# A change to a kernel

A Trainium2 kernel in Tile for eight cores. Each change is traced through the code before it is run; then its result is given, and at the end why.

## The inputs

From the reference program:

~~~python
D_MODEL = 1024
BATCH = 1
SEQ = 1024
DEPTH = 2
CHUNK = 64
N_META = 16
N_MIXERS = 2
EPS = 1e-6
GLA_HEADS = 4
GLA_KEY = D_MODEL // 2
GLA_DK = GLA_KEY // GLA_HEADS
GLA_DV = D_MODEL // GLA_HEADS
GLA_GATE_RANK = 16
GLA_TAU = 16.0
GLA_IN = 2 * GLA_KEY + 2 * D_MODEL
ATT_HEADS = 8
ATT_HEAD_DIM = D_MODEL // ATT_HEADS
KV_LATENT = 256
IDX_HEADS = 8
IDX_DIM = 64
TOPK_MAX = 256
Q_BLOCK = 128
DSA_IN = ATT_HEADS * ATT_HEAD_DIM + KV_LATENT + IDX_HEADS * IDX_DIM + IDX_DIM + IDX_HEADS
REL_BUCKETS = 32
REL_MAX_DIST = 128
D_FF = -(-(8 * D_MODEL) // (3 * 256)) * 256
N_GLA = (DEPTH + 1) // 2
N_DSA = DEPTH // 2
kernel_name = "hybrid_gla_dsa_streaming_trunk"
_drawn_inputs = setup_float32
def setup_float32(seed: int = 0) -> dict:
    key = jax.random.key(0)
    ks = jax.random.split(key, 20)
    nrm = lambda k, shape, fan_in: jax.random.normal(k, shape, jnp.float32) * fan_in ** -0.5
    gain = lambda k, shape: 1.0 + 0.05 * jax.random.normal(k, shape, jnp.float32)
    return {
        "x": jax.random.normal(ks[0], (BATCH, SEQ, D_MODEL), jnp.float32),
        "meta": jax.random.normal(ks[1], (N_META, D_MODEL), jnp.float32),
        "norm_mix": gain(ks[2], (DEPTH, D_MODEL)),
        "norm_ffn": gain(ks[3], (DEPTH, D_MODEL)),
        "norm_final": gain(ks[4], (D_MODEL,)),
        "gla_w_in": nrm(ks[5], (N_GLA, D_MODEL, GLA_IN), D_MODEL),
        "gla_w_a1": nrm(ks[6], (N_GLA, D_MODEL, GLA_GATE_RANK), D_MODEL),
        "gla_w_a2": nrm(ks[7], (N_GLA, GLA_GATE_RANK, GLA_KEY), GLA_GATE_RANK),
        "gla_b_a": 0.1 * jax.random.normal(ks[8], (N_GLA, GLA_KEY), jnp.float32),
        "gla_g_out": gain(ks[9], (N_GLA, D_MODEL)),
        "gla_w_out": nrm(ks[10], (N_GLA, D_MODEL, D_MODEL), D_MODEL),
        "dsa_w_in": nrm(ks[11], (N_DSA, D_MODEL, DSA_IN), D_MODEL),
        "dsa_g_kv": gain(ks[12], (N_DSA, KV_LATENT)),
        "dsa_w_uk": nrm(ks[13], (N_DSA, ATT_HEADS, KV_LATENT, ATT_HEAD_DIM), KV_LATENT),
        "dsa_w_uv": nrm(ks[14], (N_DSA, ATT_HEADS, KV_LATENT, ATT_HEAD_DIM), KV_LATENT),
        "dsa_w_out": nrm(ks[15], (N_DSA, ATT_HEADS * ATT_HEAD_DIM, D_MODEL), ATT_HEADS * ATT_HEAD_DIM),
        "rel_bias": 0.5 * jax.random.normal(ks[16], (REL_BUCKETS, ATT_HEADS), jnp.float32),
        "ffn_w_in": nrm(ks[17], (DEPTH, D_MODEL, 2 * D_FF), D_MODEL),
        "ffn_w_out": nrm(ks[18], (DEPTH, D_FF, D_MODEL), D_FF),
    }
def setup_float32(seed=0):
    import zlib
    import numpy as np
    out = dict(_drawn_inputs(seed))
    spreads = {}
    factors = {'dsa_g_kv': 6.639}
    for name, (base, spread) in spreads.items():
        noise = np.random.default_rng([zlib.crc32(name.encode()), seed]).standard_normal(out[name].shape)
        drawn = base * np.exp(spread * noise) if base else spread * noise
        out[name] = __import__('jax').numpy.asarray(drawn.astype(out[name].dtype))
    for name, factor in factors.items():
        out[name] = (out[name] * factor).astype(out[name].dtype)
    return out
def setup_inputs():
    return {k: jnp.asarray(v).astype(jnp.bfloat16) for k, v in setup_float32(0).items()}
~~~

## The kernel

This version passes the check below. Parts that the changes do not touch are left out, as marked.

~~~python
import ml_dtypes
import numpy as np
import concourse.bass as bass
import concourse.tile as tile
from concourse import mybir
from concourse.replica_groups import get_cc_xor_peer_info
F32 = mybir.dt.float32
F32R = mybir.dt.float32r
BF = mybir.dt.bfloat16
F16 = mybir.dt.float16
AF = mybir.ActivationFunctionType
ALU = mybir.AluOpType
AX = mybir.AxisListType
D = 1024
# ... lines 15 to 17 left out
BIG = 1.0e18
# ... lines 19 to 55 left out
def kernel(tc, ins, outs):
    nc = tc.nc
    V, S, G, T, Y = nc.vector, nc.scalar, nc.gpsimd, nc.tensor, nc.sync
# ... lines 59 to 66 left out
    vhd = V.partition_id() // 2
    gpid = G.partition_id()
# ... lines 69 to 71 left out
    with contextlib.ExitStack() as top:
# ... lines 73 to 75 left out
        dram = top.enter_context(tc.tile_pool(name="dram", bufs=1, space=bass.MemoryType.DRAM))
# ... lines 77 to 81 left out
        def refine(pool, y, m, shape, tg):
            t = pool.tile(shape, F32, name="nt" + tg)
            V.tensor_tensor(t[:], y, y, ALU.mult)
            V.scalar_tensor_tensor(t[:], t[:], -0.5, m, ALU.mult, ALU.mult)
            V.scalar_tensor_tensor(y, t[:], 1.5, y, ALU.add, ALU.mult)
# ... lines 87 to 89 left out
        qch, is_a, is_b = percore[:, 0:1], percore[:, 1:2], percore[:, 2:3]
        identb = ctile([128, 128], BF, "identb")
        identh = ctile([128, 128], F16, "identh")
# ... lines 93 to 101 left out
        for i in range(8):
            G.memset(io8[:, i : i + 1], 255.0 - i)
        hT = wk.tile([128, 8, 2, 66], F32, name="hT")
        with contextlib.ExitStack() as st:
# ... lines 106 to 110 left out
            for t in range(4):
                Y.dma_start(out=xr[:, t, :], in_=x[0, bass.ds(half * 512 + t * 128, 128), :])
# ... lines 113 to 118 left out
            G.dma_start(out=gv2[0:16, :], in_=ins["norm_ffn"].rearrange("a (k p) -> (a k) p", p=128))
            G.dma_start(out=gv2[16:18, :], in_=ins["dsa_g_kv"].rearrange("a (k p) -> (a k) p", p=128))
            G.dma_start(out=gv2[18:20, :], in_=ins["gla_g_out"].rearrange("a (k p) -> (a k) p", p=128))
            w3 = ins["gla_w_in"][0].rearrange("(k p) c -> p k c", p=128)
            wkv = pa.tile([128, 8, 400], BF, name="wkv")
            for b in range(2):
                sl = slice(4 * b, 4 * b + 4)
                Y.dma_start(out=wkv[:, sl, 0:128], in_=w3[:, sl, bass.ds(hd * 128 + 512, 128)])
                Y.dma_start(out=wkv[:, sl, 128:384], in_=w3[:, sl, bass.ds(hd * 256 + 1024, 256)])
# ... lines 128 to 132 left out
            G.dma_start(out=wa2[0:16, :], in_=ins["gla_w_a2"][0])
            G.dma_start(out=wa2[16:17, :], in_=ins["gla_b_a"][:, :])
# ... lines 135 to 138 left out
            G.dma_start(out=rb[:], in_=ins["rel_bias"][:, :])
            G.dma_start(out=ohs[:], in_=oh_d[:, :])
            wq = pa.tile([128, 8, 128], BF, name="wq")
            wr = pa.tile([128, 8, 256], BF, name="wr")
            Y.dma_start(out=wq[:], in_=w3[:, :, bass.ds(hd * 128, 128)])
            Y.dma_start(out=percore[:], in_=per_d[bass.ds(pid, 1), :, :].rearrange("a p c -> (a p) c"))
            Y.dma_start(out=wr[:], in_=w3[:, :, bass.ds(hd * 256 + 2048, 256)])
            xo = pa.tile([128, D], BF, name="xo")
            mo = pa.tile([2, D], BF, name="mo")
            Y.dma_start(out=xo[0:64, :], in_=x[0, bass.ds(pid * 64, 64), :])
            Y.dma_start(out=xo[64:128, :], in_=x[0, bass.ds(pid * 64 + 512, 64), :])
            Y.dma_start(out=mo[:], in_=meta[bass.ds(pid * 2, 2), :])
# ... lines 151 to 153 left out
            V.tensor_copy(identh[:], ident)
# ... lines 155 to 164 left out
            V.tensor_copy(pick[:, 0:1], pick[:, bass.ds(vhd * 2, 1)])
# ... lines 166 to 202 left out
            def square(t):
                n, src = (128, xr[:, t, :]) if t < 4 else (16, mr[:])
                junk = pa2.tile([128, D], F32, name="junk", tag="junk")
                S.activation(junk[0:n, :], src, AF.Square, accum_out=ss[0:n, t : t + 1])
            for ko in range(8):
                tp = ps.tile([128, 528], BF, name="tp", **(dict(tag=f"kv{ko % 4}") if ko % 4 > 1 else dict(tag="a", bufs=2)))
# ... lines 209 to 213 left out
                S.activation(hh[:, ko, :], tp[:], AF.Copy, scale=gT[:, ko : ko + 1])
                V.scalar_tensor_tensor(hl[:, ko, :], tp[:], gT[:, ko : ko + 1], hh[:, ko, :], ALU.mult, ALU.subtract)
# ... lines 216 to 229 left out
            V.tensor_scalar(ms[:], ss[:], 1.0 / D, EPS, ALU.mult, ALU.add)
            S.activation(rs[:], ms[:], AF.Ln)
            S.activation(rs[:], rs[:], AF.Exp, scale=-0.5)
# ... lines 233 to 254 left out
            def v_rows(t):
                S.activation(vsb[:, t, :], kvp[t][:, 128:384], AF.Copy, scale=rs2[:, t : t + 1])
# ... lines 257 to 273 left out
            V.tensor_reduce(msum[0:16, 0, :], mmp[0:16, 0].rearrange("p a w -> p w a"), AX.X, ALU.add)
# ... lines 275 to 280 left out
            for b in range(2):
                V.tensor_scalar(na[:, H[b]], zp[:, H[b]], 0.0, None, ALU.max)
                V.scalar_tensor_tensor(na[:, H[b]], zp[:, H[b]], 0.0, na[:, H[b]], ALU.min, ALU.subtract)
                S.activation(na[:, H[b]], na[:, H[b]], AF.Exp)
# ... lines 285 to 291 left out
            for b in range(2):
                S.activation(na[:, H[b]], na[:, H[b]], AF.Ln, bias=1.0)
            V.tensor_scalar(nm[:], zm[:], 0.0, None, ALU.max)
            V.scalar_tensor_tensor(nm[:], zm[:], 0.0, nm[:], ALU.min, ALU.subtract)
            for b in range(2):
                V.scalar_tensor_tensor(gsb[:, H[b]], zp[:, H[b]], 0.0, na[:, H[b]], ALU.min, ALU.subtract)
            S.activation(nm[:], nm[:], AF.Exp)
            S.activation(nm[:], nm[:], AF.Ln, bias=1.0)
            V.scalar_tensor_tensor(gm[:], zm[:], 0.0, nm[:], ALU.min, ALU.subtract)
# ... lines 301 to 307 left out
            for b in range(2):
                q_mm(b)
                T.matmul(rcp[:, H[b]], umat, gsb[:, H[b]], start=True, stop=True)
                S.activation(
                    ee[:, 2 * b : 2 * b + 2, :].rearrange("p a b -> p (a b)"), rcp[:, H[b]], AF.Exp, scale=1.0 / 16.0
# ... lines 313 to 327 left out
            V.tensor_reduce(msum[:, 1:7, :], mmp[:, 1:7].rearrange("p s a w -> p s w a"), AX.X, ALU.add)
# ... lines 329 to 333 left out
            S.activation(dec[:], totp[:], AF.Exp, scale=1.0 / 16.0)
# ... lines 335 to 338 left out
            smeta = pa.tile([128, 256], F32, name="smeta")
# ... lines 340 to 342 left out
            for c in range(8):
# ... lines 344 to 346 left out
                if c == 0:
                    V.tensor_copy(loc[:, 0, :], kvo)
                    G.tensor_copy(cum[:, 0:1], dec[:, 0:1])
                else:
                    V.scalar_tensor_tensor(state[c], state[c - 1], dec[:, c : c + 1], kvo, ALU.mult, ALU.add)
                    G.tensor_tensor(cum[:, c : c + 1], cum[:, c - 1 : c], dec[:, c : c + 1], ALU.mult)
                if c in (1, 3, 5):
                    q_mm(3 + c // 2)
                if c == 1:
                    rcm = ps.tile([128, 16], F32, name="rcm", tag="a", bufs=2)
                    T.matmul(rcm[:], gm[:], umat[0:16, 0:16], start=True, stop=True)
                    S.activation(kdm[:], rcm[:], AF.Exp, scale=1.0 / 16.0)
# ... lines 359 to 364 left out
                if c == 5:
                    smp = ps.tile([128, 256], F32, name="smp", tag="a", bufs=2)
                    T.matmul(smp[:], mrow[:, 0:128], mrow[:, 128:384], start=True, stop=True)
                    S.copy(smeta[:], smp[:])
            for ko in (6, 7):
                q_mm(ko)
            G.tensor_copy(sfin[:, 256:257], cum[:, 7:8])
            sall = pa.tile([128, 8, 257], F32, name="sall")
            with tc.collective(replica_groups=GROUPS, shared_outs=[sall[:]], sems=1) as cc:
                inc = cc.remote_dma_broadcast_einops(sall[:], sfin[:], remote_sem=cc.sems[0], repeat="R p f -> S p R f")
                cc.wait_inc(cc.sems[0], inc, acquire=[sall[:]])
# ... lines 376 to 384 left out
                o = ps.tile([128, 256], F32, name="rp", tag="m", bufs=2)
                for ko in range(8):
                    for src in (hh, hl):
                        T.matmul(
                            o[:],
                            src[:, ko, t * 128 : (t + 1) * 128],
                            wr[:, ko, :],
                            start=ko == 0 and src is hh,
                            stop=ko == 7 and src is hl,
                        )
                return o
            def r_gate(t, o):
                S.activation(srg[:, t, :], o[:], AF.Silu, scale=rs[:, t : t + 1])
            def residual(k2):
                tp = ps.tile([128, 2, 132], BF, name="tpo", tag="a", bufs=2)
                for k in range(2):
                    ko = 2 * k2 + k
                    T.transpose(tp[:, k, 0:128], xo[:, ko * 128 : (ko + 1) * 128], identb[:])
                    T.transpose(tp[:, k, 128:130], mo[:, ko * 128 : (ko + 1) * 128], identb[0:2, 0:2])
                S.copy(hT[:, 2 * k2 : 2 * k2 + 2, :, 0:64], tp[:, :, 0:128].rearrange("p k (a b) -> p k a b", a=2))
                for a in range(2):
                    V.tensor_copy(hT[:, 2 * k2 : 2 * k2 + 2, a, 64:66], tp[:, :, 128:130])
            rp0 = r_mm(0)
            comb = pa.tile([128, 8, 2, 2, 66], F16, name="comb")
            omp = ps.tile([128, 2, 16], F32, name="omp", tag="a", bufs=2)
            for e in range(2):
                T.matmul(omp[:, e, :], smeta[:, e * 128 : (e + 1) * 128], qm[:], start=True, stop=True)
            omr = pa.tile([128, 2, 16], F32, name="omr")
            omq = pa.tile([128, 2, 16], F32, name="omq")
# ... lines 414 to 419 stand in the diff
                T.matmul(
                    op[c // 2][p0 : p0 + 64, :],
                    qT[:, c * 64 : (c + 1) * 64],
                    state[c],
                    start=True,
                    stop=False,
                    skip_group_check=True,
                )
                if c == 3:
                    osp = ps.tile([128, 16], F32, name="osp", tag="a", bufs=2)
                    for e in range(2):
                        T.matmul(osp[:], onesf[:], omq[:, e, :], start=e == 0, stop=e == 1)
                    mm = pa.tile([128, 16], F32, name="mm")
                    my = pa.tile([128, 1, 16], F32, name="my")
                    V.tensor_scalar(mm[:], osp[:], 1.0 / 256.0, EPS, ALU.mult, ALU.add)
                    S.activation(my[:, 0, :], mm[:], AF.Ln)
# ... lines 436 to 447 stand in the diff
            oy = pa.tile([128, 4], F32, name="oy")
            ot = pa.tile([128, 4], F32, name="ot")
            ojk = pa.tile([128, 256], F32, name="ojk")
            for t in range(4):
                T.matmul(
                    op[t][:], qc[:, t * 128 : (t + 1) * 128], sin[:], start=False, stop=True, skip_group_check=True
                )
                S.activation(ojk[:], op[t][:], AF.Square, accum_out=oss[:, t : t + 1])
            gps2 = ps.tile([128, 20], BF, name="gps2", tag="a", bufs=2)
            T.transpose(gps2[:], gv2[:], identb[0:20, 0:20])
            V.tensor_copy(gT[:, 16:36], gps2[:])
            V.tensor_tensor(om[:], oss[:], rs2n[:, 0:4], ALU.mult)
            S.activation(oy[:], om[:], AF.Ln, bias=epsc[:, 0:1])
            S.activation(oy[:], oy[:], AF.Exp, scale=-0.5)
            act_set("silu_and_others")
            V.tensor_scalar(om[:], om[:], EPS, None, ALU.add)
            V.tensor_tensor(ot[:], oy[:], oy[:], ALU.mult)
            V.tensor_tensor(oy[:], oy[:], rs[:, 0:4], ALU.mult)
            V.scalar_tensor_tensor(ot[:], ot[:], -0.5, om[:], ALU.mult, ALU.mult)
            V.scalar_tensor_tensor(oy[:], ot[:], 1.5, oy[:], ALU.add, ALU.mult)
            def head_gate(t):
                f = pa2.tile([128, 256], F32, name="ogf", tag="ogf", bufs=4)
                V.scalar_tensor_tensor(f[:], op[t][:], oy[:, t : t + 1], srg[:, t, :], ALU.mult, ALU.mult)
                return f
            def flip(t, f):
                tpc = []
                for e in range(2):
                    o = ps.tile([128, 128], F32, name="tpc", **(dict(tag="a", bufs=2) if e else dict(tag=f"kv{t}")))
                    T.transpose(o[:], f[:, e * 128 : (e + 1) * 128], ident)
                    tpc.append(o[:].rearrange("p (s w) -> p s w", w=64))
                for e in range(2):
                    S.activation(comb[:, 2 * t : 2 * t + 2, 0, e, 0:64], tpc[e], AF.Copy, scale=gT[:, 34 + e : 35 + e])
                for e in range(2):
                    hi, lo = [comb[:, 2 * t : 2 * t + 2, a, e, 0:64] for a in range(2)]
                    V.scalar_tensor_tensor(lo, tpc[e], gT[:, 34 + e : 35 + e], hi, ALU.mult, ALU.subtract)
# ... lines 483 to 496 left out
            for e in range(2):
# ... lines 498 to 501 left out
                V.scalar_tensor_tensor(lo, src, g, hi, ALU.mult, ALU.subtract)
# ... lines 503 to 508 left out
            for c in range(5):
                tb = ps.tile([8, 416], F32, name="tb", **(dict(tag="m", bufs=2) if c < 2 else dict(tag=f"kv{c - 2}")))
# ... lines 511 to 515 left out
            G.dma_start(out=tabd[:], in_=tabs[:])
            ogr = wk.tile([128, 8, 264], F16, name="ogr", tag="oh")
# ... lines 518 to 533 left out
        kc = pw2.tile([128, 1040], F32, name="kc")
        bias = pw1.tile([128, 8, 1040], BF, name="bias")
        ukT = pw1.tile([128, 8, 2, 128], BF, name="ukT")
        def load_dsa():
            for r in range(2):
                Y.dma_start(out=wkd[:, :, r * 64 : r * 64 + 64], in_=src[:, :, 1792:1856])
            Y.dma_start(out=wd[:, :, 1280:1864], in_=src[:, :, 1280:1864])
            Y.dma_start(out=wd[:, :, 0:1280], in_=src[:, :, 0:1280])
            Y.dma_start(out=uk[:], in_=ins["dsa_w_uk"][0].rearrange("h (e p) d -> p h e d", p=128))
            Y.dma_start(out=uv[:], in_=ins["dsa_w_uv"][0].rearrange("h (e p) d -> p h e d", p=128))
            Y.dma_start(out=kc[:], in_=kc_d[0:1, :].to_broadcast([128, 1040]))
        def acc_banks(ps, nm):
            t = [ps.tile([128, 512], F32, name=f"{nm}{b}", tag=f"acc{b}") for b in range(3)]
            return t, [
                t[b][:, 0 : n * 132].rearrange("p (a w) -> p a w", a=n) for b, n in enumerate((3, 3, 2))
            ]
        pbc = contextlib.ExitStack()
        psbc = pbc.enter_context(tc.psum_pool(name="psBC", bufs=1))
        accBt, accB = acc_banks(psbc, "accB")
        rv = ogr[:].rearrange("p r (a e w) -> p r a e w", a=2, e=2)
        for m in range(8):
            o = accBt[m // 3][:, (m % 3) * 132 : (m % 3) * 132 + 132]
            for kk in range(8):
                for a in range(2):
                    T.matmul(
                        o,
                        wgo[:, kk, m * 128 : (m + 1) * 128],
                        rv[:, 2 * (kk // 2) : 2 * (kk // 2) + 2, a, kk % 2, :],
                        start=kk == 0 and a == 0,
# ... lines 563 to 569 stand in the diff
            for b, (k0, k1) in enumerate(((0, 3), (3, 6), (6, 8))):
                n = k1 - k0
                if add is not None:
                    V.tensor_tensor(src[:, k0:k1, :], src[:, k0:k1, :], add[b], ALU.add)
                S.activation(sq[:, k0:k1, :], src[:, k0:k1, :], AF.Square)
                G.tensor_tensor(
                    hg[:, k0:k1, :],
                    src[:, k0:k1, :],
                    gT[:, gcol + k0 : gcol + k1].unsqueeze(2).to_broadcast([128, n, ntok]),
                    ALU.mult,
                )
                for k in range(k0, k1):
                    T.matmul(sp[:], onesr[:], sq[:, k, :], start=k == 0, stop=k == 7)
            y = pool.tile([128, ntok], F32, name="y" + tg)
            m = pool.tile([128, ntok], F32, name="m" + tg)
            S.activation(y[:], sp[:], AF.Ln, bias=epsc[:, 0:1], scale=1.0 / D)
            S.activation(y[:], y[:], AF.Exp, scale=-0.5)
            if precise:
                V.tensor_scalar(m[:], sp[:], 1.0 / D, EPS, ALU.mult, ALU.add)
                refine(pool, y[:], m[:], [128, ntok], tg)
            yb = y[:].unsqueeze(1).to_broadcast([128, 2, ntok])
            for k2 in range(4):
                sl = slice(2 * k2, 2 * k2 + 2)
                if precise:
                    V.tensor_tensor(hg[:, sl, :], hg[:, sl, :], yb, ALU.mult)
                    S.copy(hi_out[:, sl, :], hg[:, sl, :])
                    G.tensor_tensor(lo_out[:, sl, :], hg[:, sl, :], hi_out[:, sl, :], ALU.subtract)
# ... lines 597 to 603 stand in the diff
            for b, (k0, k1) in enumerate(((0, 3), (3, 6), (6, 8))):
                n = k1 - k0
                V.tensor_tensor(src[:, k0:k1, :], src[:, k0:k1, :], add[b], ALU.add)
                V.tensor_tensor(
                    hg[:, k0:k1, :],
                    src[:, k0:k1, :],
                    gT[:, gcol + k0 : gcol + k1].unsqueeze(2).to_broadcast([128, n, 132]),
                    ALU.mult,
                )
                S.copy(hi[:, k0:k1, :], hg[:, k0:k1, :])
                S.activation(sq[:, k0:k1, :], src[:, k0:k1, :], AF.Square)
                (G if b < 2 else V).tensor_tensor(lo[:, k0:k1, :], hg[:, k0:k1, :], hi[:, k0:k1, :], ALU.subtract)
            for k in range(8):
                T.matmul(sp[:], onesr[:], sq[:, k, :], start=k == 0, stop=k == 7)
            y = pool.tile([128, 132], F32, name="y" + tg)
            m = pool.tile([128, 132], F32, name="m" + tg)
            S.activation(y[:], sp[:], AF.Ln, bias=epsc[:, 0:1], scale=1.0 / D)
            S.activation(y[:], y[:], AF.Exp, scale=-0.5)
            V.tensor_scalar(m[:], sp[:], 1.0 / D, EPS, ALU.mult, ALU.add)
            refine(pool, y[:], m[:], [128, 132], tg)
            return y, hg
        def ffn_load(i, j, pool=ffp):
            w = pool.tile([128, 8, 2, 256], BF, name="fw", tag="fw")
            src = ins["ffn_w_in"][i].rearrange("(k p) c -> p k c", p=128)
            Y.dma_start(out=w[:, :, 0, :], in_=src[:, :, j * 256 : (j + 1) * 256])
            Y.dma_start(out=w[:, :, 1, :], in_=src[:, :, FF + j * 256 : FF + (j + 1) * 256])
            w2 = pool.tile([128, 2, D], BF, name="fw2", tag="fw2")
            Y.dma_start(
                out=w2[:], in_=ins["ffn_w_out"][i, j * 256 : (j + 1) * 256, :].rearrange("(a p) c -> p a c", p=128)
# ... lines 633 to 641 left out
        ) as ps:
            hh = pc.tile([128, 8, 132], BF, name="hhc")
            hl = pc.tile([128, 8, 132], F16, name="hlc")
# ... lines 645 to 648 left out
            def down(j, hi, lo):
                w2 = fl[j][1]
                for a in range(2):
                    for m in range(8):
                        b = m // 3
                        o = accCt[b][:, (m % 3) * 132 : (m % 3) * 132 + 132]
                        for src in (hi, lo):
# ... lines 656 to 663 left out
                            started.add(b)
            def tables():
                for blk in range(2):
                    off = (960 - 512 * blk) - gpid * 64
                    for c0, w, d in ((0, 1024, 16), (1024, 16, 0)):
                        win = tabd[:, bass.ds(off + d, w + 63)]
                        srcb = bass.AP(
                            tensor=win.tensor, offset=win.offset, ap=[[1, 64], [2080, 8], [1, w]]
                        )
                        G.dma_start(out=bias[blk * 64 : blk * 64 + 64, :, c0 : c0 + w], in_=srcb)
# ... lines 674 to 679 left out
            for j in range(11):
# ... lines 681 to 694 left out
                up = pc2.tile([128, 2, 132], F32, name="up", tag="up")
                V.tensor_tensor(sg[:], gu[0][:], yb, ALU.mult)
                S.activation(sg[:], sg[:], AF.Silu)
                V.tensor_tensor(up[:], gu[1][:], yb, ALU.mult)
                V.tensor_tensor(sg[:], sg[:], up[:], ALU.mult)
                ahi = pc2.tile([128, 2, 132], F16, name="ahi", tag="ahi")
                alo = pc2.tile([128, 2, 132], BF, name="alo", tag="alo")
                S.copy(ahi[:], sg[:])
                V.tensor_tensor(alo[:], sg[:], ahi[:], ALU.subtract)
                pend.append((j, ahi, alo))
                if j == 1:
                    tables()
                if len(pend) > 1:
                    down(*pend.pop(0))
            act_set(LNEXP)
            down(*pend.pop(0))
        oT = wk.tile([128, 8, 128], F16, name="oT")
        wdo = cst.tile([128, 8, D], BF, name="wdo", tag="wo")
        Y.dma_start(out=wdo[:], in_=ins["dsa_w_out"][0].rearrange("(k p) c -> p k c", p=128))
        PIECES = ((0, 512, 0, 64), (512, 512, 66, 64), (1024, 16, 64, 2))
        with contextlib.ExitStack() as st:
            pd = st.enter_context(tc.sbuf_pool(name="pd", bufs=1))
            pdr = tc.alloc_tile_pool(name="pdr", bufs=1, side="right")
            hh = pdr.tile([128, 8, 132], BF, name="hhd")
            hl = pdr.tile([128, 8, 132], F16, name="hld")
            hn = pdr.tile([128, 8, 132], F16, name="hnd")
            hv = [t[:].rearrange("p k (a b) -> p k a b", a=2)[:, :, :, 0:64] for t in (hh, hl, hn)]
            kall = pdr.tile([128, 8, 264], F16, name="kall")
# ... lines 723 to 729 stand in the diff
            pjs = contextlib.ExitStack()
            psJ = pjs.enter_context(tc.psum_pool(name="psJ", bufs=1, side="right"))
            qa = pd.tile([128, 4, 128], F16, name="qa")
            qb = pd.tile([128, 4, 128], F16, name="qb")
            def idx_mm(qp, j, i):
                for ko in range(8):
                    T.matmul(
                        qp[:],
                        wd[:, ko, 1280 + j * 128 : 1408 + j * 128],
                        hv[i][:, ko],
                        start=ko == 0 and i == 0,
                        stop=ko == 7 and i == 1,
                    )
            def idx_new():
                return psJ.tile([128, 2, 64], F32, name="qpi", tag="pj", bufs=2)
            def idx_out(j, qp):
                qf = pd.tile([128, 2, 64], F32, name="qf", tag="qf", bufs=2)
                V.tensor_tensor(qf[:], qp[:], y[:].rearrange("p (a b) -> p a b", a=2)[:, :, 0:64], ALU.mult)
                qpf = qf[:].rearrange("p a b -> p (a b)")
                S.copy(qa[0:64, j, :], qpf[0:64, :])
                S.copy(qb[64:128, j, :], qpf[64:128, :])
                V.tensor_tensor(qa[64:128, j, :], qpf[0:64, :], qa[0:64, j, :], ALU.subtract)
                V.tensor_tensor(qb[0:64, j, :], qpf[64:128, :], qb[64:128, j, :], ALU.subtract)
            pdn = contextlib.ExitStack()
            ps = pdn.enter_context(tc.psum_pool(name="psN", bufs=1))
            pdn.enter_context(
                tc.manual_schedule(
                    engines={mybir.EngineType.PE, mybir.EngineType.Activation, mybir.EngineType.DVE}
                )
            )
            wp2 = ps.tile([128, 512], F32, name="wp2")
# ... lines 761 to 768 stand in the diff
            ty = pd.tile([128, 132], F32, name="tyd")
            banks = [(0, 3), (3, 6), (6, 8)]
            for b, (k0, k1) in enumerate(banks):
                V.tensor_tensor(hT2[:, k0:k1, :], hT2[:, k0:k1, :], accC[b], ALU.add)
                S.activation(sq[:, k0:k1, :], hT2[:, k0:k1, :], AF.Square)
                if b == 0:
                    keep_warm(2)
                for k in range(k0, k1):
                    T.matmul(sp[:], onesr[:], sq[:, k, :], start=k == 0, stop=k == 7)
            def hi_part(b):
                k0, k1 = banks[b]
                S.copy(hh[:, k0:k1, :], hg[:, k0:k1, :])
            def lo_part(b, e):
                k0, k1 = banks[b]
                e.tensor_tensor(hl[:, k0:k1, :], hg[:, k0:k1, :], hh[:, k0:k1, :], ALU.subtract)
            for b, (k0, k1) in enumerate(banks):
                gb = gT[:, 8 + k0 : 8 + k1].unsqueeze(2).to_broadcast([128, k1 - k0, 132])
                V.tensor_tensor(hg[:, k0:k1, :], hT2[:, k0:k1, :], gb, ALU.mult)
            for b in range(3):
                hi_part(b)
            S.activation(y[:], sp[:], AF.Ln, bias=epsc[:, 0:1], scale=1.0 / D)
            S.activation(y[:], y[:], AF.Exp, scale=-0.5)
            lo_part(0, G)
            lo_part(1, V)
            lo_part(2, V)
            V.tensor_scalar(my[:], sp[:], 1.0 / D, EPS, ALU.mult, ALU.add)
            V.tensor_tensor(ty[:], y[:], y[:], ALU.mult)
            V.scalar_tensor_tensor(ty[:], ty[:], -0.5, my[:], ALU.mult, ALU.mult)
            V.scalar_tensor_tensor(y[:], ty[:], 1.5, y[:], ALU.add, ALU.mult)
# ... lines 798 to 812 left out
            ks = pd.tile([128, 2, 132], F16, name="ks")
            ky = pd.tile([128, 132], F32, name="ky")
            V.tensor_tensor(ky[:], kp[:], y[:], ALU.mult)
            S.copy(ks[:, 0, :], ky[:])
            V.tensor_tensor(ks[:, 1, :], ky[:], ks[:, 0, :], ALU.subtract)
# ... lines 818 to 822 left out
            for k2 in range(4):
                sl = slice(2 * k2, 2 * k2 + 2)
                V.tensor_tensor(
                    hn[:, sl, :], hg[:, sl, :], y[:].unsqueeze(1).to_broadcast([128, 2, 132]), ALU.mult
# ... lines 827 to 829 left out
            V.tensor_scalar(negm[:], kc[:], qch, -BIG, ALU.is_gt, ALU.mult)
# ... lines 831 to 834 left out
            ):
# ... lines 836 to 851 left out
                ws = pd.tile([128, 8], F32, name="ws")
                V.tensor_scalar(ws[:], wp[:], 8.0**-0.5 * 0.125 * 2.0**-40, None, ALU.mult)
# ... lines 854 to 863 left out
                csq = pd.tile([128, 2, 132], F32R, name="csq")
                S.activation(csq[:], cpz[:], AF.Square)
                def send_latent():
# ... lines 867 to 869 left out
                    cy = pd.tile([128, 132], F32, name="cy")
                    S.activation(cy[:], cps[:], AF.Ln, bias=epsc[:, 0:1], scale=1.0 / 256.0)
                    S.activation(cy[:], cy[:], AF.Exp, scale=-0.5)
                    cs = pd.tile([128, 2, 132], F16, name="cs")
                    for e in range(2):
                        V.scalar_tensor_tensor(
                            cs[:, e, :], cpz[:, e, :], gT[:, 32 + e : 33 + e], cy[:], ALU.mult, ALU.mult
                        )
                    with tc.collective(replica_groups=GROUPS, shared_outs=[call[:]], sems=1) as cc:
                        inc = cc.remote_dma_broadcast_einops(
                            call[:], cs[:].rearrange("p a w -> p (a w)"), remote_sem=cc.sems[0], repeat="R p f -> S p R f"
                        )
                        cc.wait_inc(cc.sems[0], inc, acquire=[call[:]])
                kv5 = kall[:].rearrange("p r (a w) -> p r a w", a=2)
                for h in range(8):
                    spp = ps.tile([128, 1040], F32, name="spp", tag="sc", bufs=2, padded_shape=[128, 1536])
                    j = h // 2
                    for c0, n, w0, ww in PIECES:
                        T.matmul(
                            spp[:, c0 : c0 + n],
                            (qa, qb)[h % 2][:, j, :],
                            kv5[:, :, 0, w0 : w0 + ww],
                            start=True,
                            stop=False,
                        )
                        T.matmul(
                            spp[:, c0 : c0 + n],
                            (qa, qb)[h % 2][:, j, :],
                            kv5[:, :, 1, w0 : w0 + ww],
# ... lines 899 to 930 stand in the diff
                    for ko in range(8):
                        T.matmul(
                            qp[:], wd[:, ko, h * 128 : (h + 1) * 128], hv[2][:, ko], start=ko == 0, stop=ko == 7
                        )
                    S.copy(qs[:, h, :], qp[:].rearrange("p a b -> p (a b)"))
                scale_scores()
                for h in range(8):
                    qp = psJ.tile([128, 2, 128], F32, name="qpl", tag="pj", bufs=2)
                    for e in range(2):
                        T.matmul(qp[:, e, :], ukT[:, h, e, :], qs[:, h, :], start=True, stop=True)
                    S.activation(qlat[:, :, h, :], qp[:], AF.Copy, scale=128.0**-0.5)
                pdr.release()
                pw2.release()
                pl = st.enter_context(tc.sbuf_pool(name="pl", bufs=1, side="right", reuse_waits="tile"))
                lg = pl.tile([128, 8, 1040], F32, name="lg")
                prs = [pl.tile([128, 1152], F16, name=f"pr{i}") for i in range(3)]
                for pr in prs:
                    G.memset(pr[:, 1040:1152], 0.0)
                mid = [pd.tile([128, 3], F32, name=f"mid{i}") for i in range(2)]
                V.memset(mid[0][:, 0:1], 0.125)
                cnts = pd.tile([128, NR], F32, name="cnts")
                cj = pd.tile([128, 1040], F16, name="cj")
                for i in range(NR):
                    m, m2 = mid[i % 2], mid[(i + 1) % 2]
                    step = 0.25 * 0.5 ** (i + 2)
                    last = step if i == NR - 1 else 0.0
                    G.tensor_scalar(m[:, 1:2], m[:, 0:1], last - step, None, ALU.add)
                    G.tensor_scalar(m[:, 2:3], m[:, 0:1], last + step, None, ALU.add)
# ... lines 959 to 968 stand in the diff
                cnt = pd.tile([128, 1], F32, name="cnt")
                V.tensor_scalar(low[:], cnts[:], 0.0, -1.0e6, ALU.is_ge, ALU.mult)
                V.tensor_tensor_reduce(low[:], low[:], cnts[:], 1.0, -255.5, ALU.add, ALU.max, accum_out=cnt[:])
                V.tensor_scalar(cnt[:], cnt[:], 255.5, 248.0, ALU.add, ALU.max)
                eq = pd.tile([128, 8], F32, name="eq")
# ... lines 974 to 980 stand in the diff
                        for e in range(2):
                            T.matmul(
                                lp[:, c0 : c0 + n],
                                qlat[:, e, h, :],
                                cv5[:, :, e, w0 : w0 + ww],
                                start=e == 0,
                                stop=False,
                            )
                        T.matmul(lp[:, c0 : c0 + n], jb[:], bias[:, h, c0 : c0 + n], start=False, stop=True)
                    S.copy(lg[:, h, :], lp[:])
                cmeta = pd.tile([128, 2, 16], F16, name="cmeta")
                for e in range(2):
                    G.tensor_copy(cmeta[:, e, :].rearrange("p (r w) -> p r w", r=8), cv5[:, :, e, 64:66])
                for b in range(3):
                    kts = range(4 * b, min(4 * b + 4, 9))
                    n = 128 if b < 2 else 16
                    tpc = psJ.tile([128, 4, 2, 128], F16, name="tpk", tag="pj", bufs=2)
                    for e in range(2):
                        if b == 2:
                            T.transpose(tpc[0:16, 0, e, :], cmeta[:, e, :], identh[:])
                            continue
                        for r in range(8):
                            p0 = (r % 2) * 64
                            T.transpose(
                                tpc[p0 : p0 + 64, r // 2, e, :], cv5[:, r, e, 66 * b : 66 * b + 64], identh[:]
                            )
                    S.copy(crow[0:n, 4 * b : 4 * b + len(kts)], tpc[0:n, 0 : len(kts)])
            pjs.close()
            with tc.psum_pool(name="psE", bufs=2) as ps, tc.sbuf_pool(name="pe2", bufs=2) as pe2, tc.manual_schedule(
# ... lines 1010 to 1030 stand in the diff
                    for b in range(3):
                        kts = range(4 * b, min(4 * b + 4, 9))
                        pt = ps.tile([128, 4, 128], F32, name="pt", tag="pt", bufs=6)
                        for kt in kts:
                            T.matmul(
                                pt[:, kt - 4 * b, :], pr[:, kt * 128 : kt * 128 + 128], dg[:], start=True, stop=True
                            )
                        (V.tensor_copy if b == 0 else S.copy)(
                            pts[:, 4 * b : 4 * b + len(kts), :], pt[:, 0 : len(kts), :]
                        )
                    return pts
                def mix(h, pts):
                    up = ps.tile([128, 2, 128], F32, name="upE", tag="up", bufs=1)
                    for e in range(2):
                        for kt in range(9):
                            T.matmul(up[:, e, :], crow[:, kt, e, :], pts[:, kt, :], start=kt == 0, stop=kt == 8)
                    ul = pe2.tile([128, 2, 128], F16, name="ul", tag="ul")
                    S.copy(ul[:], up[:])
                    return ul
                def head(h, ul):
                    ov = ps.tile([128, 128], F32, name="ov", tag="ov", bufs=1)
                    for e in range(2):
                        T.matmul(ov[:], uv[:, h, e, :], ul[:, e, :], start=e == 0, stop=e == 1)
                    V.tensor_copy(oT[:, h, :], ov[:])
                s = [soft(0), soft(1)]
                d = [diag(*s[0])]
                s.append(soft(2))
                tt = turn(0, *d[0])
                d.append(diag(*s[1]))
# ... lines 1060 to 1074 left out
        with contextlib.ExitStack() as st:
# ... lines 1076 to 1080 left out
            for b in range(2):
# ... lines 1082 to 1092 left out
                V.tensor_tensor(
# ... lines 1094 to 1096 left out
                    ALU.add,
                )
            hh = pg.tile([128, 8, 128], F16, name="hhg")
# ... lines 1100 to 1109 left out
            G.memset(oall[:], 0.0)
# ... lines 1111 to 1143 left out
            hg = pg.tile([128, D], F32, name="hgf")
# ... lines 1145 to 1147 left out
            for n in range(2):
# ... lines 1149 to 1153 left out
                V.tensor_tensor(hrow[:, half_n], hrow[:, half_n], acc[n][:], ALU.add)
                S.activation(fsq[:, half_n], hrow[:, half_n], AF.Square, accum_out=fs[:, n : n + 1])
                (V, G)[n].tensor_tensor(hg[:, half_n], hrow[:, half_n], gnf[:, half_n], ALU.mult)
            fm = pg.tile([128, 1], F32, name="fm")
            fy = pg.tile([128, 1], F32, name="fy")
            V.tensor_tensor(fm[:], fs[:, 0:1], fs[:, 1:2], ALU.add)
            S.activation(fy[:], fm[:], AF.Ln, bias=epsc[:, 0:1], scale=1.0 / D)
            S.activation(fy[:], fy[:], AF.Exp, scale=-0.5)
            ob = pg.tile([128, D], BF, name="ob")
            S.activation(ob[:, 0:320], hg[:, 0:320], AF.Copy, scale=fy[:, 0:1])
            V.tensor_scalar(ob[:, 320:D], hg[:, 320:D], fy[:], None, ALU.mult)
# ... lines 1165 to 1196 left out
~~~

## The check

Each version is built for the chip and then run in the instruction-level simulator with its race detector on. The run must end, and the outputs must be finite and agree with the reference within bounds. A version can fail by a data race, a semaphore race, a deadlock, NaN or inf, wrong values, a read of memory that it has not written, or a refusal by the build. The simulator fills memory that was never written with NaN and refuses most reads of bytes that still belong to an earlier tile. Tile gives a tile its slot at its first write; tiles of one tag take their slots in the order in which the code first writes them, while other ready work may be reordered; a deadlock over slots is found when the kernel is built.

## Change 1, to the kernel above

~~~diff
--- before.py
+++ after.py
@@ -414,6 +414,12 @@
             er = pa.tile([128, 2, 16], F32, name="er")
             V.tensor_copy(omr[:], omp[:])
             V.tensor_tensor(omq[:], omr[:], omr[:], ALU.mult)
+            mine = sall[:, bass.ds(vhd * 2, 1), :].rearrange("p a f -> p (a f)")
+            cb = pa.tile([128, 1], F32, name="cb")
+            sin = pa.tile([128, 256], F32, name="sin")
+            V.scalar_tensor_tensor(cb[:], mine[:, 256:257], is_b, is_a, ALU.mult, ALU.add)
+            V.tensor_scalar(sin[:], smeta[:], cb[:], None, ALU.mult)
+            V.scalar_tensor_tensor(sin[:], mine[:, 0:256], is_b, sin[:], ALU.mult, ALU.add)
             op = [ps.tile([128, 256], F32, name=f"op{t}", tag=f"kv{t}") for t in range(4)]
             for c in range(8):
                 p0 = (c % 2) * 64
@@ -436,12 +442,6 @@
                     S.activation(my[:, 0, :], my[:, 0, :], AF.Exp, scale=-0.5)
                     refine(pa, my[:, 0, :], mm[:], [128, 16], "m")
                     V.tensor_tensor(omr[:], omr[:], my[:].to_broadcast([128, 2, 16]), ALU.mult)
-            mine = sall[:, bass.ds(vhd * 2, 1), :].rearrange("p a f -> p (a f)")
-            cb = pa.tile([128, 1], F32, name="cb")
-            sin = pa.tile([128, 256], F32, name="sin")
-            V.scalar_tensor_tensor(cb[:], mine[:, 256:257], is_b, is_a, ALU.mult, ALU.add)
-            V.tensor_scalar(sin[:], smeta[:], cb[:], None, ALU.mult)
-            V.scalar_tensor_tensor(sin[:], mine[:, 0:256], is_b, sin[:], ALU.mult, ALU.add)
             residual(0)
             oss = pa.tile([128, 4], F32, name="oss")
             om = pa.tile([128, 4], F32, name="om")
@@ -563,7 +563,7 @@
                         stop=kk == 7 and a == 1,
                     )
         def norm_T(pool, ps, ps_tag, src, gcol, ntok, precise, hi_out, lo_out, tg, add=None):
-            big = dict(tag="rl", bufs=3) if tg == "d" else {}
+            big = dict(tag="rl", bufs=5) if tg == "d" else {}
             sq = pool.tile([128, 8, ntok], F32R, name="sq" + tg, **big)
             hg = pool.tile([128, 8, ntok], F32, name="hg" + tg, **big)
             sp = ps.tile([128, ntok], F32, name="sp" + tg, tag=ps_tag, bufs=2 if ps_tag == "pj" else 1)
@@ -597,7 +597,7 @@
                 else:
                     V.tensor_tensor(hi_out[:, sl, :], hg[:, sl, :], yb, ALU.mult)
         def norm_raw(pool, ps, src, add, gcol, hi, lo, tg):
-            big = dict(tag="rl", bufs=3) if tg == "d" else {}
+            big = dict(tag="rl", bufs=5) if tg == "d" else {}
             sq = pool.tile([128, 8, 132], F32R, name="sq" + tg, **big)
             hg = pool.tile([128, 8, 132], F32, name="hg" + tg, **big)
             sp = ps.tile([128, 132], F32, name="sp" + tg, tag="sp")
@@ -723,7 +723,6 @@
             call = pd.tile([128, 8, 264], F16, name="call")
             qlat = pd.tile([128, 2, 8, 128], F16, name="qlat")
             sc = pd.tile([128, 1040], F32, name="sc")
-            sc2 = pd.tile([128, 1040], F32, name="sc2")
             crow = pd.tile([128, 9, 2, 128], F16, name="crow")
             G.memset(crow[:, 8], 0.0)
             negm = pd.tile([128, 1040], F32, name="negm")
@@ -761,8 +760,8 @@
             def keep_warm(n):
                 for _ in range(n):
                     T.matmul(wp2[:], identb[:], wd[:, 0, 0:512], start=True, stop=True)
-            sq = pd.tile([128, 8, 132], F32R, name="sqd", tag="rl", bufs=3)
-            hg = pd.tile([128, 8, 132], F32, name="hgd", tag="rl", bufs=3)
+            sq = pd.tile([128, 8, 132], F32R, name="sqd", tag="rl", bufs=5)
+            hg = pd.tile([128, 8, 132], F32, name="hgd", tag="rl", bufs=5)
             sp = ps.tile([128, 132], F32, name="spd")
             y = pd.tile([128, 132], F32, name="yd")
             my = pd.tile([128, 132], F32, name="myd")
@@ -899,32 +898,37 @@
                             start=False,
                             stop=True,
                         )
-                    rl = pd.tile([128, 1040], F32, name="rl", tag="rl", bufs=3)
+                    rl = pd.tile([128, 1040], F32, name="rl", tag="rl", bufs=5)
                     S.activation(rl[:], spp[:], AF.Relu)
                     if h == 0:
                         send_latent()
-                        G.tensor_scalar(sc2[:], rl[:], ws[:, 0:1], None, ALU.mult)
-                        G.tensor_tensor(negm[:], negm[:], sc2[:], ALU.add)
+                    if h in (0, 2, 4):
+                        V.tensor_scalar(rl[:], rl[:], ws[:, h : h + 1], None, ALU.mult)
+                        G.tensor_tensor(negm[:], negm[:], rl[:], ALU.add)
                     elif h == 1:
                         V.tensor_scalar(sc[:], rl[:], ws[:, 1:2], None, ALU.mult)
                     else:
                         V.scalar_tensor_tensor(sc[:], rl[:], ws[:, h : h + 1], sc[:], ALU.mult, ALU.add)
                 cv5 = call[:].rearrange("p r (e w) -> p r e w", e=2)
                 us = pd.tile([128, 1040], F16, name="us")
+                scp = pd.tile([128, 1040], F32, name="scp", tag="rl", bufs=5)
                 lo0 = pd.tile([128, 1], F32, name="lo0")
                 hi0 = pd.tile([128, 1], F32, name="hi0")
                 inv = pd.tile([128, 1], F32, name="inv")
-                off = pd.tile([128, 1], F32, name="off")
+                nlo = pd.tile([128, 1], F32, name="nlo")
                 lo1 = pd.tile([128, 1], F32, name="lo1")
                 V.tensor_tensor_reduce(sc[:], sc[:], negm[:], 1.0, -3.0e38, ALU.add, ALU.max, accum_out=hi0[:])
                 V.tensor_reduce(lo0[:], sc[:, 0:256], AX.X, ALU.min)
-                G.tensor_scalar(lo1[:], lo0[:], -0.5 * BIG, None, ALU.max)
+                G.tensor_scalar(nlo[:], lo0[:], -1.0, None, ALU.mult)
+                G.tensor_scalar(lo1[:], lo0[:], -0.5 * BIG, lo0[:], ALU.max, ALU.subtract)
                 V.tensor_tensor(inv[:], hi0[:], lo0[:], ALU.subtract)
                 V.tensor_scalar(inv[:], inv[:], 1.0e-20, 4.004, ALU.max, ALU.mult)
                 V.reciprocal(inv[:], inv[:])
-                V.scalar_tensor_tensor(off[:], lo0[:], -1.0, inv[:], ALU.mult, ALU.mult)
+                off = pd.tile([128, 1], F32, name="off")
+                V.tensor_tensor(off[:], nlo[:], inv[:], ALU.mult)
                 def scale_scores():
                     S.activation(us[:], sc[:], AF.Relu, bias=off[:, 0:1], scale=inv[:, 0:1])
+                    S.activation(scp[:], sc[:], AF.Identity, bias=nlo[:, 0:1])
                 qs = pd.tile([128, 8, 128], F16, name="qs")
                 for h in range(8):
                     qp = psJ.tile([128, 2, 64], F32, name="qpa", tag="pj", bufs=2)
@@ -959,10 +963,8 @@
                     V.tensor_scalar(cj[:], us[:], m[:, 0:1], -255.5, ALU.is_ge, ALU.add, accum_out=cnts[:, i : i + 1])
                     V.tensor_scalar(m2[:, 0:1], cnts[:, i : i + 1], m[:, 1:2], m[:, 2:3], ALU.max, ALU.min)
                 hib = mid[NR % 2][:, 0:1]
-                above = pd.tile([128, 1040], BF, name="above")
-                V.tensor_scalar(above[:], us[:], hib, -BIG, ALU.is_ge, ALU.mult)
-                tmp = pd.tile([128, 1040], F32, name="tmp", tag="rl", bufs=3)
-                V.tensor_tensor(tmp[:], above[:], sc[:], ALU.add)
+                tmp = pd.tile([128, 1040], F32, name="tmp", tag="rl", bufs=5)
+                V.scalar_tensor_tensor(tmp[:], us[:], hib, scp[:], ALU.is_lt, ALU.mult)
                 m8 = pd.tile([128, 8], F32, name="m8")
                 V.max(m8[:], tmp[:])
                 low = pd.tile([128, NR], F32, name="low")
@@ -974,7 +976,7 @@
                 V.tensor_scalar(eq[:], io8[:], cnt[:], -2.0 * BIG, ALU.not_equal, ALU.mult)
                 thr = pd.tile([128, 1], F32, name="thr")
                 V.tensor_tensor_reduce(eq[:], eq[:], m8[:], 1.0, lo1[:, 0:1], ALU.add, ALU.max, accum_out=thr[:])
-                V.tensor_scalar(negm[:], sc[:], thr[:], -BIG, ALU.is_lt, ALU.mult)
+                V.tensor_scalar(negm[:], scp[:], thr[:], -BIG, ALU.is_lt, ALU.mult)
                 for h in range(8):
                     lp = ps.tile([128, 1040], F32, name="lp", tag="sc", bufs=2, padded_shape=[128, 1536])
                     for c0, n, w0, ww in PIECES:
@@ -1010,21 +1012,19 @@
                 engines={mybir.EngineType.PE, mybir.EngineType.Activation, mybir.EngineType.DVE}
             ):
                 def soft(h):
-                    mx = pe2.tile([128, 1], F32, name="mx", tag="mx")
+                    nmx = pe2.tile([128, 1], F32, name="nmx", tag="nmx")
                     V.tensor_tensor_reduce(
-                        lg[:, h, :], lg[:, h, :], negm[:], 1.0, -3.0e38, ALU.add, ALU.max, accum_out=mx[:]
+                        lg[:, h, :], lg[:, h, :], negm[:], -1.0, 3.0e38, ALU.add, ALU.min, accum_out=nmx[:]
                     )
-                    nmx = pe2.tile([128, 1], F32, name="nmx", tag="nmx")
-                    G.tensor_scalar(nmx[:], mx[:], -1.0, None, ALU.mult)
                     pr = prs[h % 3]
                     sm = pe2.tile([128, 1], F32, name="sm", tag="sm", bufs=4)
-                    S.activation(pr[:, 0:1040], lg[:, h, :], AF.Exp, bias=nmx[:, 0:1], accum_out=sm[:])
+                    S.activation(pr[:, 0:1040], lg[:, h, :], AF.Exp, bias=nmx[:, 0:1], scale=-1.0, accum_out=sm[:])
                     return pr, sm
                 def diag(pr, sm):
-                    ri = pe2.tile([128, 1], F32, name="ri", tag="ri")
+                    dg = pe2.tile([128, 128], F16, name="dgr", tag="dgr", bufs=3)
+                    ri = pe2.tile([128, 1], F32, name="ri", tag="ri", bufs=3)
                     V.reciprocal(ri[:], sm[:])
-                    dg = pe2.tile([128, 128], F16, name="dgr", tag="dgr", bufs=3)
-                    V.tensor_scalar(dg[:], identh[:], ri[:], None, ALU.mult)
+                    G.tensor_scalar(dg[:], identh[:], ri[:], None, ALU.mult)
                     return pr, dg
                 def turn(h, pr, dg):
                     pts = pe2.tile([128, 9, 128], F16, name="ptS", tag="ptS")
~~~

### Trace

1. Hunks in order.
 - A: `mine`, `cb`, `sin` move ahead of the `op` loop (pool `pa`; reads `sall`, `smeta`, `is_a`, `is_b`).
 - B, C, E: tag `rl` goes from 3 to 5 slots at `norm_T`, `norm_raw`, `sqd`, `hgd`.
 - D: `sc2` disappears.
 - F: score heads 0, 2, 4 are scaled in place on Vector and added to `negm` on GpSimd. New `scp` (tag `rl`) and `nlo`; `lo1` gets a second operand, `off` is recomputed, and `scale_scores` gains an Identity.
 - G: `above` goes, and `tmp` becomes `(us < hib) * scp`.
 - H: the final `negm` compares `scp` with `thr`.
 - I: `soft` negates the logits, and `mx` goes.
 - J: `diag` scales `dg` on GpSimd, and `ri` gets 3 slots.

2. Hunk A, the data. `cc.wait_inc(cc.sems[0], inc, acquire=[sall[:]])` stands above both positions, and `S.copy(smeta[:], smp[:])` runs at c = 5 of the earlier state loop, so both are written before `sin`. Outside the moved lines, `sin` is first read by the matmul with `start=False` after the `op` loop. No line between the two positions writes `mine`, `cb` or `sin`. The bytes and names are right.

3. Hunk A, waiting. Does Vector now block on the peers before work that the peers need? The broadcast reads `sfin`, built from `cum` and the states, all before the `op` loop. A core's send therefore needs nothing that follows `cb`. The c == 3 block (`mm`, `refine`) merely starts later. No cycle.

4. Tag `rl`, sizes and slots. A slot is 8·132·4 = 4224 bytes; two more add 8448. Removed are `sc2` at 4160 and `above` at 2080, so `pd` grows by about 2208 bytes per partition, plus one padded scalar. The pool total needs left-out lines and cannot be formed. All printed users now say `bufs=5`, `scp` and `tmp` included.

5. Tag `rl`, order of first writes: `sq`, `hg`, rl0, rl1, rl2 fill five slots. rl3 and rl4 can take those of `sq` and `hg`, whose last printed readers (the `sp` matmuls, `lo_part` and the `hn` loop) come earlier. rl5, rl6 and rl7 each need any free slot of the tag: rl0 is freed by GpSimd's add into `negm`, rl1 by Vector's `sc` write. `scp` and `tmp` each take a free slot of the tag. `scp` lives until the final `negm`, but the only later tile of the tag that is printed is `tmp`, which can take another slot, so nothing waits on it. Could GpSimd hold rl0 while waiting inside `send_latent`? That wait needs only the other cores' `cs`, each issued within h == 0, before any rl5. No deadlock.

6. Heads. h = 0 goes to `negm`, h = 1 starts `sc`, h = 2 goes to `negm`, 3 to `sc`, 4 to `negm`, and 5, 6, 7 to `sc`. After `if h == 0: send_latent()` a separate `if h in (0, 2, 4)` begins, so h = 0 is not lost and `sc` is written before h = 3 reads it. The sum is completed by `V.tensor_tensor_reduce(sc[:], sc[:], negm[:], ...)`. In-place `rl` goes ACT, Vector, GpSimd as tracked dependencies. The Trainium skill's SBUF page lets such a Vector op and GpSimd block each other at the shared port, which costs time only.

7. Operands. `lo1 = max(lo0, -0.5 BIG) - lo0` on GpSimd has an immediate and an fp32 [128, 1] scalar, all in SBUF. `nlo` is written on GpSimd before `off` and before ACT reads it as bias. Identity is one of the cheap functions that the Trainium skill's ScalarE page places in every table set, and the bias is a per-partition pointer. Since `off = nlo * inv = -lo0 * inv`, `us` is as before.

8. Is the shifted threshold equal to the old one? An ordinary row has no mask in columns 0 to 255: `lo0` is finite, `lo1` = 0, and 256 values are at least `lo0`, so the 256th largest has `scp` ≥ 0. In `tmp`, chosen elements become 0, those below `hib` keep `scp`, and masked ones stay near -1e18. The wanted value is non-negative, so the zeros cannot displace it; if it is 0 itself, `thr` = 0 and `scp < 0` drops the rest. Selection by `cnt` and `io8` (255 - i) is unchanged. The subtraction may round two scores into a tie; that touches at most an occasional key.

9. An early row with masks in those columns: `lo0` = -1e18, as small addends round away. `nlo` = 1e18, valid `scp` = 1e18, masked `scp` = 0, and `lo1` = 0.5e18. With fewer than 256 valid keys, `us` of valid keys is about 0.2497, above the final `hib`; `tmp` is 0 everywhere, so `thr` = 0.5e18. Valid keys pass and masked ones get -BIG. Does losing the score digits hurt? If a row has slightly more than 256 valid keys (16 meta plus tokens below 255), `hib` ends above 0.2497, `tmp` = 1e18 for the valid keys, and `thr` = 1e18 keeps all of them. That is up to 15 extra keys in about 15 rows. The old form took the eighth largest of `sc` there, so the new set is nearer the full 256. No new error of size.

10. Hunk I. With scale -1.0 on the sum, `lg` = -(lg + negm) and the reduction by min from 3.0e38 gives -max. Then `Exp(scale=-1.0, bias=nmx)` is exp(x - max); masked entries give exp(-1e18) = 0. This depends on the scale multiplying the result of the add; the other printed calls use 1.0 and do not settle that, and the Trainium skill does not say. The line `scale=-1.0, accum_out=sm[:]` is consistent with that reading. `nmx` is written before ACT reads it, and `mx` has no remaining reader.

11. Hunk J. `dg` is F16 in SBUF, as is `identh`, and `ri` is fp32 in SBUF; GpSimd touches no PSUM. `ri` is written by Vector first, and `dg` reaches TensorE through a tracked wait. `dg` keeps 3 slots, each freed by the `pt` matmuls of that head. GpSimd's memsets of `pr` precede in code and wait on none of this. Nothing blocks.

12. No certain fault was found. The riskiest new access is `tmp` and `negm` through `scp`; it closes on `lo1` moving by the same `lo0` and on the 256 columns behind `lo0`. What stays open is the place of the -1.0 scale in the reduce and the unformed SBUF total with about 2.2 KiB added. The forecast is a pass, with wrong values or a space refusal as the remaining risks.

Verdict before the run: it passes the check (chance of passing: 77 in 100).

### Result

The version passed the check.

## Why change 1 passed

A near version produced NaN or inf:

~~~text
concourse.bass_interp.WorkerFailure: Worker process crashed during simulation: 2 (exit code 1), 4 (exit code 1), 5 (exit code 1), 6 (exit code 1)
Worker 2 raised bass_rust.NonfiniteError: us_2720 has 24576 nonfinite elements, 18.461538461538463%
(The other workers' errors are in this exception's `raised`, and on stderr.)
~~~

From that version to this one:

~~~diff
--- before.py
+++ after.py
@@ -925,6 +925,8 @@
                 V.tensor_scalar(inv[:], inv[:], 1.0e-20, 4.004, ALU.max, ALU.mult)
                 V.reciprocal(inv[:], inv[:])
-                V.tensor_scalar(us[:], sc[:], lo0[:], inv[:], ALU.subtract, ALU.mult)
+                off = pd.tile([128, 1], F32, name="off")
+                V.tensor_tensor(off[:], nlo[:], inv[:], ALU.mult)
                 def scale_scores():
+                    S.activation(us[:], sc[:], AF.Relu, bias=off[:, 0:1], scale=inv[:, 0:1])
                     S.activation(scp[:], sc[:], AF.Identity, bias=nlo[:, 0:1])
                 qs = pd.tile([128, 8, 128], F16, name="qs")
~~~

The riskiest place is `us`, an F16 tile computed from scores that contain masked entries near -BIG, that is -1e18. This version keeps `S.activation(us[:], sc[:], AF.Relu, bias=off[:, 0:1], scale=inv[:, 0:1])`, as the kernel before the change did: where `lo0` is an unmasked score, a masked entry becomes a huge negative number before the function, and Relu makes it 0 before the F16 write.

The near version wrote `V.tensor_scalar(us[:], sc[:], lo0[:], inv[:], ALU.subtract, ALU.mult)`. The affine part is the same, since `off` is `nlo * inv`, or -lo0 times `inv`, but there is no clamp, so in those rows about -1e18 times `inv` exceeds the F16 range. The message reports 24576 nonfinite elements in `us_2720`. A [128, 1040] tile has 133120, and 24576 of them is the printed 18.46 %; it equals 64 rows times 384, likely the masked keys of one block. Only the lines shown differ, one line replaced by three, so the cause is pinned.

The deciding rule is the check's demand for finite values, together with the F16 type in the code. In this version 0 also compares safely in `ALU.is_lt` against `hib`, so in those rows masked entries keep their large negative `scp` in `tmp`. On a chip the near version is not run.

The trace in hindsight. The outcome was reached without the clamp: step 7 says "`us` is as before", which is true, but never asks what a masked score becomes in F16. Steps 8 and 9 decided the selection and hold for its result.

Step 9 is likely false in "up to 15 extra keys in about 15 rows". It assumes a mask by token. A 64-row token mask, with blocks aligned to 64, would total an odd multiple of 32, while 24576 is 32 times 768. With masking by 64-token chunk, rows that reach 256 tokens have at least 272 valid keys and an unmasked `lo0`, and the earlier ones have at most 208, so such rows number 0. That step rested on the left-out contents of `kc` and `percore`.

Step 5 is false in treating `cc.wait_inc` inside `send_latent` as a wait that GpSimd might sit in. By default that call executes nothing and holds no engine; this core's later accesses to `call` wait for the count. Its conclusion of no deadlock stands.

The doubts of step 12 are settled by the build for the SBUF total, and for the simulator only for the -1.0 scale.

To carry over. When a normalisation of masked scores moves to another instruction or a narrower type, check that the clamp still acts before the narrow write, using the mask constant times the scale on rows whose minimum is an unmasked score.
